# A change to a kernel

A Trainium2 kernel in Tile for eight cores. Each change is traced through the code before it is run; then its result is given, and at the end why.

## The inputs

From the reference program:

~~~python
D_MODEL = 1024
BATCH = 1
SEQ = 512
DEPTH = 1
D_MIX = D_MODEL
D_HGRN = D_MIX // 2
HGRN_HEAD_DIM = 128
HGRN_HEADS = D_HGRN // HGRN_HEAD_DIM
HGRN_CHUNK = 64
D_ATTN = D_MIX - D_HGRN
ATTN_HEAD_DIM = 64
ATTN_HEADS = D_ATTN // ATTN_HEAD_DIM
DILATED_PATTERNS = ((128, 1), (512, 4), (2048, 16))
D_IN_PROJ = 4 * D_HGRN + 3 * D_ATTN
N_EXPERTS = 32
TOP_K = 4
D_EXPERT = D_MODEL
SWIGLU_ALPHA = 1.702
SWIGLU_LIMIT = 7.0
MOE_BLOCK = 128
NORM_EPS = 1e-6
kernel_name = 'hymba_hgrn2_dilated_moe_block'
_drawn_inputs = setup_float32
def setup_float32(seed: int = 0) -> dict:
    key = jax.random.key(0)
    ks = jax.random.split(key, 16)
    f32 = jnp.float32
    nrm = lambda k, shape, scale: jax.random.normal(k, shape, f32) * scale
    return {
        'x': jax.random.normal(ks[0], (BATCH, SEQ, D_MODEL), f32),
        'norm1_g': 1.0 + nrm(ks[1], (DEPTH, D_MODEL), 0.02),
        'w_in': nrm(ks[2], (DEPTH, D_MODEL, D_IN_PROJ), D_MODEL ** -0.5),
        'hgrn_lb_logits': nrm(ks[3], (DEPTH + 1, D_HGRN), 0.5),
        'hgrn_norm_g': 1.0 + nrm(ks[4], (DEPTH, D_HGRN), 0.02),
        'attn_norm_g': 1.0 + nrm(ks[5], (DEPTH, D_ATTN), 0.02),
        'w_out': nrm(ks[6], (DEPTH, D_MIX, D_MODEL), D_MIX ** -0.5),
        'norm2_g': 1.0 + nrm(ks[7], (DEPTH, D_MODEL), 0.02),
        'router_w': nrm(ks[8], (DEPTH, D_MODEL, N_EXPERTS), D_MODEL ** -0.5),
        'router_b': nrm(ks[9], (DEPTH, N_EXPERTS), 0.01),
        'w_up': nrm(ks[10], (DEPTH, N_EXPERTS, D_MODEL, 2 * D_EXPERT), D_MODEL ** -0.5),
        'b_up': nrm(ks[11], (DEPTH, N_EXPERTS, 2 * D_EXPERT), 0.01),
        'w_down': nrm(ks[12], (DEPTH, N_EXPERTS, D_EXPERT, D_MODEL), D_EXPERT ** -0.5),
        'b_down': nrm(ks[13], (DEPTH, N_EXPERTS, D_MODEL), 0.01),
        'final_norm_g': 1.0 + nrm(ks[14], (D_MODEL,), 0.02),
    }
def setup_float32(seed=0):
    import zlib
    import numpy as np
    out = dict(_drawn_inputs(seed))
    spreads = {}
    factors = {'hgrn_norm_g': 3.163, 'b_up': 8.0, 'b_down': 8.0, 'final_norm_g': 2.872}
    for name, (base, spread) in spreads.items():
        noise = np.random.default_rng([zlib.crc32(name.encode()), seed]).standard_normal(out[name].shape)
        drawn = base * np.exp(spread * noise) if base else spread * noise
        out[name] = __import__('jax').numpy.asarray(drawn.astype(out[name].dtype))
    for name, factor in factors.items():
        out[name] = (out[name] * factor).astype(out[name].dtype)
    return out
def setup_inputs():
    return {k: jnp.asarray(v).astype(jnp.bfloat16) for k, v in setup_float32(0).items()}
~~~

## The kernel

This version passes the check below. Parts that the changes do not touch are left out, as marked.

~~~python
import numpy as np
import ml_dtypes
import concourse.bass as bass
import concourse.tile as tile
from concourse import mybir
F32 = mybir.dt.float32
BF16 = mybir.dt.bfloat16
F16 = mybir.dt.float16
U8 = mybir.dt.uint8
ALU = mybir.AluOpType
ACTF = mybir.ActivationFunctionType
AX = mybir.AxisListType
NP_BF16 = ml_dtypes.bfloat16
EPS = 1e-6
LOG_FLOOR = float(np.exp(-10.0))
P = 128
GROUPS = [list(range(8))]
def input_shard_spec():
    s8 = ("core_a", "core_b", "hbm")
    return {
        "w_up": (None, s8, None, None),
        "b_up": (None, s8, None),
        "w_down": (None, s8, None, None),
    }
def _consts():
    q = np.arange(P)[:, None]
    k = np.arange(P)[None, :]
    def logc(off):
        d = q - k + off
        c = ((d >= 0) & (d <= 128)).astype(np.float64)
        c += (d >= 0) & (d % 4 == 0)
        c += (d >= 0) & (d % 16 == 0)
        return np.where(c > 0, 8.0 * np.log(np.maximum(c, 1e-9)), -1e9)
    far, prev, diag = logc(256), logc(128), logc(0)
    amask = np.concatenate([far, far, prev, diag], axis=1).astype(np.float32)
    causal = (q <= k).astype(np.uint8)
    causal4 = np.tile(causal, (1, 4))
    ustrict = (q < k).astype(NP_BF16)
    ones = np.ones((P, P), NP_BF16)
    iota1 = np.tile(np.arange(1, P + 1)[None, :], (P, 1)).astype(NP_BF16)
    sel = np.zeros((P, 4, 64), NP_BF16)
    for p in range(P):
        for t in range(4):
            sel[p, t, t * 16 + p % 16] = 1
    ident = np.eye(P).astype(NP_BF16)
    cb = np.concatenate([ident, ustrict, ones, iota1, sel.reshape(P, 256)], axis=1)
    identf = np.eye(P).astype(np.float32)
    cf = np.concatenate([amask, identf], axis=1)
    return cb, cf, causal4
def kernel(tc, ins, outs):
    nc = tc.nc
    out = outs[0]
    V, S, G, T, SP = nc.vector, nc.scalar, nc.gpsimd, nc.tensor, nc.sync
# ... lines 54 to 56 left out
    cu_d = nc.inline_tensor(cu_np, name="cu")
    x_d = ins["x"][0]
    w_in_d = ins["w_in"][0]
    pid = nc.partition_id()
    import contextlib
    with contextlib.ExitStack() as es, nc.allow_non_contiguous_dma("small strided loads"), nc.allow_low_precision("16-bit pipeline"):
        wpool = es.enter_context(tc.sbuf_pool(name="wexp", bufs=2))
# ... lines 64 to 68 left out
        def ps(tag, shape, dt=F32, bufs=2):
            return ppool.tile(shape, dt, name=tag, tag=tag, bufs=bufs)
        S.preload_act_table_set("natural_log_exp_and_others")
        zw = cpool.tile([P, 128], BF16, name="zw")
        V.memset(zw[:], 0.0)
        cb = cpool.tile([P, 768], BF16, name="cbt")
        ident = cb[:, 0:128]
        ustrict = cb[:, 128:256]
        ones = cb[:, 256:384]
        iota1 = cb[:, 384:512]
        sel = cb[:, 512:768].rearrange("p (t c) -> p t c", t=4)
        identf = cpool.tile([P, P], F32, name="identf")
        identh = cpool.tile([P, P], F16, name="identh")
        xrT = cpool.tile([P, 8, 64], BF16, name="xrT")
        grow = cpool.tile([16, P], BF16, name="grow")
        gcol = cpool.tile([P, 16], F32, name="gcol")
        gcatf = gcol[:, 0:8]
        g2f = gcol[:, 8:16]
        rw = cpool.tile([P, 8, 32], BF16, name="rw")
        rwf = cpool.tile([P, 8, 32], F32, name="rwf")
        rbb = cpool.tile([64, 32], BF16, name="rbb")
        bdn = cpool.tile([32, 1024], BF16, name="bdn")
        bur = cpool.tile([32, 256], BF16, name="bur")
        bu = cpool.tile([P, 2, 32], F32, name="bu")
        x1 = cpool.tile([64, 1024], F32, name="x1")
        eps = cpool.tile([P, 1], F32, name="eps")
        mhalf = cpool.tile([P, 1], F32, name="mhalf")
        V.memset(eps[:], EPS)
        G.memset(mhalf[:], -0.5)
        def rsqrt_act(o, i, tmp):
            S.activation(tmp, i, ACTF.Ln, bias=eps[0 : i.shape[0], :])
            S.activation(o, tmp, ACTF.Exp, scale=-0.5)
        def rsqrt(o, i):
            G.tensor_scalar(o, i, EPS, None, ALU.add)
            G.tensor_tensor(o, o, mhalf[0 : o.shape[0], :], ALU.pow)
        mpool = mix.enter_context(tc.sbuf_pool(name="mix", bufs=1))
        xt = mpool.tile([P, 4, 1024], BF16, name="xt")
        w_in = mpool.tile([P, 8, 576], BF16, name="w_in")
        w_inh = w_in[:].bitcast(F16)
        cf = mpool.tile([P, 512], F32, name="cft")
        cu = mpool.tile([P, 512], U8, name="cut")
        g1 = mpool.tile([8, P], BF16, name="g1")
        lbl = mpool.tile([P, 2], BF16, name="lbl")
        w_out = wopool.tile([P, 8, 1024], BF16, name="w_out")
        S.dma_start(out=cb[:, 0:128], in_=cb_d[:, 0:128])
        S.dma_start(out=g1[:], in_=ins["norm1_g"][0].rearrange("(k p) -> k p", p=P))
# ... lines 115 to 122 left out
        G.dma_start(out=lbl[:], in_=ins["hgrn_lb_logits"][:, :].rearrange("l c -> c l")[bass.ds(head * 128, 128), :])
        G.dma_start(out=cf[:], in_=cf_d[:, 0:512])
        G.dma_start(out=cu[:], in_=cu_d[:, :])
        G.dma_start(out=grow[0:4, :], in_=ins["hgrn_norm_g"][0].rearrange("(k p) -> k p", p=P))
        G.dma_start(out=grow[4:8, :], in_=ins["attn_norm_g"][0].rearrange("(k p) -> k p", p=P))
        G.dma_start(out=grow[8:16, :], in_=ins["norm2_g"][0].rearrange("(k p) -> k p", p=P))
        G.dma_start(out=cb[:, 128:768], in_=cb_d[:, 128:768])
# ... lines 130 to 132 left out
        SP.dma_start(out=rw[:], in_=ins["router_w"][0].rearrange("(k p) c -> p k c", p=P))
        SP.dma_start(out=rbb[:], in_=ins["router_b"][:, :].broadcast_to([64, 32]))
        SP.dma_start(out=bdn[:], in_=ins["b_down"][0])
        SP.dma_start(out=bur[:], in_=ins["b_up"][0].rearrange("e (m c) -> (e m) c", m=8))
        wu, wd, wq, gates = [], [], [], []
        def alloc_expert(pu, pd_):
            wu.append(pu.tile([P, 8, 8, 256], BF16, name="wu", tag="wu"))
            wd.append(pd_.tile([P, 8, 1024], BF16, name="wd", tag="wd"))
# ... lines 141 to 144 left out
        def wdma(o, i):
            one = SP.dma_start(out=o, in_=i)
            if len(wq) >= 3:
                tc.add_manual_dep(one.ins, wq[-3].ins.name, sync_dep, reason="weight stream depth")
            if wq:
                tc.add_manual_dep(one.ins, wq[-1].ins.name, order_dep, reason="weight stream order")
            for n, after in gates:
                if len(wq) == n:
                    tc.add_manual_dep(one.ins, after.ins.name, sync_dep, reason="exchange first")
            wq.append(one)
        def load_up(e):
            uv = ins["w_up"][0, e].rearrange("(k p) c -> p k c", p=P)
            for j in range(8):
                wdma(wu[e][:, j, :, :], uv[:, :, j * 256 : (j + 1) * 256])
        def load_down(e):
            dv = ins["w_down"][0, e].rearrange("(k p) c -> p k c", p=P)
            for k in range(0, 8, 2):
                wdma(wd[e][:, k : k + 2, :], dv[:, k : k + 2, :])
        def load_expert(e):
            load_up(e)
            load_down(e)
        def warm(n, after=None):
            pw = ps("y", [P, 512])
            with contextlib.ExitStack() as st:
                if after is not None:
                    st.enter_context(tc.issue_after(after.ins))
                for _ in range(n):
                    T.matmul(pw[:], zw[:], zw[:].unsqueeze(1).broadcast_to([P, 4, 128]), start=True, stop=True)
        ssq = mpool.tile([P, 4], F32, name="ssq")
        r1 = mpool.tile([P, 4], F32, name="r1")
        lnt = mpool.tile([P, 4], F32, name="lnt")
        junk = mpool.tile([P, 1024], BF16, name="junk")
        g1f = mpool.tile([P, 8], F32, name="g1f")
        onesf = mpool.tile([P, P], F32, name="onesf")
        xT = mpool.tile([P, 8, 512], BF16, name="xT")
        V.memset(onesf[:], 1.0)
        V.tensor_copy(identf[:], ident)
        V.tensor_copy(identh[:], ident)
        pt = ps("tp", [P, 1024], BF16)
        T.transpose(pt[:, 0:8], g1[:], ident[0:8, 0:8])
        V.tensor_copy(g1f[:], pt[:, 0:8])
        warm(7)
        for c in range(4):
            S.activation(junk[:], xt[:, c, :], ACTF.Square, scale=1.0 / 32, accum_out=ssq[:, c : c + 1])
            pt = ps("tp", [P, 1024], BF16)
            for k in range(8):
                last_t = T.transpose(pt[:, k * 128 : (k + 1) * 128], xt[:, c, k * 128 : (k + 1) * 128], ident)
            warm(2 if c < 3 else 3, last_t)
            V.tensor_copy(xT[:, :, c * 128 : (c + 1) * 128], pt[:].rearrange("p (k t) -> p k t", k=8))
        rsqrt_act(r1[:], ssq[:], lnt[:])
        prb = ps("y", [P, 512])
        for c in range(4):
            dg = mpool.tile([P, P], F32, name="dg", tag="dg", bufs=2)
            V.tensor_scalar(dg[:], identf[:], r1[:, c : c + 1], None, ALU.mult)
            T.matmul(prb[:, c * 128 : (c + 1) * 128], onesf[:], dg[:], start=True, stop=True)
        rB = mpool.tile([P, 512], F32, name="rB")
        S.copy(rB[:], prb[:])
        def scale_w(eng, o, n):
            eng.tensor_tensor(w_inh[:, :, o : o + n], w_in[:, :, o : o + n], g1f[:].unsqueeze(2).broadcast_to([P, 8, n]), ALU.mult)
        G.tensor_tensor(w_inh[:, 0:4, 0:128], w_in[:, 0:4, 0:128], g1f[:, 0:4].unsqueeze(2).broadcast_to([P, 4, 128]), ALU.mult)
        V.tensor_tensor(w_inh[:, 4:8, 0:128], w_in[:, 4:8, 0:128], g1f[:, 4:8].unsqueeze(2).broadcast_to([P, 4, 128]), ALU.mult)
        scale_w(G, 128, 128)
        scale_w(G, 256, 128)
        scale_w(G, 384, 192)
        def proj(o):
            p_ = ps("mm", [P, 512], bufs=4)
            for k in range(8):
                T.matmul(p_[:], w_inh[:, k, o : o + 128], xT[:, k, :], start=k == 0, stop=k == 7)
            return p_
        lb = mpool.tile([P, 4], F32, name="lb")
        G.tensor_tensor(lb[:, 3:4], lbl[:, 1:2], lbl[:, 0:1], ALU.subtract)
        S.activation(lb[:, 3:4], lb[:, 3:4], ACTF.Exp)
        V.tensor_scalar(lb[:, 3:4], lb[:, 3:4], 1.0, None, ALU.add)
        V.reciprocal(lb[:, 0:1], lb[:, 3:4])
        V.tensor_scalar(lb[:, 1:2], lb[:, 0:1], -1.0, 1.0, ALU.mult, ALU.add)
        V.tensor_scalar(lb[:, 2:3], lb[:, 0:1], -1.0, None, ALU.add)
        lbf = mpool.tile([P, 1], F32, name="lbf")
        V.tensor_scalar(lbf[:], lb[:, 0:1], LOG_FLOOR, None, ALU.max)
        pf = proj(0)
        sig = mpool.tile([P, 512], F32, name="sig")
        lf = mpool.tile([P, 512], F32, name="lf")
        bb = mpool.tile([P, 512], F32, name="bb")
        V.tensor_tensor(sig[:], pf[:], rB[:], ALU.mult)
        S.activation(sig[:], sig[:], ACTF.Exp, scale=-1.0)
        S.activation(sig[:], sig[:], ACTF.Ln, bias=onesf[:, 0:1])
        S.activation(sig[:], sig[:], ACTF.Exp, scale=-1.0)
        S.activation(lf[:], sig[:], ACTF.Ln, scale=lb[:, 1:2], bias=lbf[:])
        V.tensor_tensor_scan(bb[:], onesf[:, 0:1].broadcast_to([P, 512]), lf[:], 0.0, ALU.mult, ALU.add)
        ksb = mpool.tile([P, 512], F16, name="ksb")
        G.tensor_scalar(ksb[:], sig[:], lb[:, 2:3], lb[:, 1:2], ALU.mult, ALU.add)
        pq = proj(128)
        qsb = mpool.tile([P, 512], F16, name="qsb")
        V.tensor_tensor(qsb[:], pq[:], rB[:], ALU.mult)
        pa = proj(256)
        aq = mpool.tile([64, 512], F16, name="aq")
        ak = mpool.tile([64, 512], F16, name="ak")
        V.tensor_tensor(aq[:], pa[0:64, :], rB[0:64, :], ALU.mult)
        V.tensor_tensor(ak[:], pa[64:128, :], rB[64:128, :], ALU.mult)
        vav = mpool.tile([P, 4, 128], F16, name="vav")
        gr = mpool.tile([P, 4, 64], F32, name="gr")
        sg = mpool.tile([P, 4, 64], F32, name="sg")
        for c2 in range(2):
            p_ = ps("mm", [P, 2, 256], bufs=4)
            for c in range(2):
                for k in range(8):
                    t0 = (c2 * 2 + c) * 128
                    T.matmul(p_[:, c, 0:192], xT[:, k, t0 : t0 + 128], w_inh[:, k, 384:576], start=k == 0, stop=k == 7)
            rb2 = r1[:, c2 * 2 : c2 * 2 + 2].unsqueeze(2)
            V.tensor_tensor(vav[:, c2 * 2 : c2 * 2 + 2, :], p_[:, :, 0:128], rb2.broadcast_to([P, 2, 128]), ALU.mult)
            V.tensor_tensor(gr[:, c2 * 2 : c2 * 2 + 2, :], p_[:, :, 128:192], rb2.broadcast_to([P, 2, 64]), ALU.mult)
        S.activation(sg[:], gr[:], ACTF.Exp, scale=-1.0)
        S.activation(sg[:], sg[:], ACTF.Ln, bias=onesf[:, 0:1])
        S.activation(sg[:], sg[:], ACTF.Exp, scale=-1.0)
        G.tensor_tensor(sg[:], sg[:], gr[:], ALU.mult)
        mx = mpool.tile([P, 4], F32, name="mx")
        rs = mpool.tile([P, 4], F32, name="rs")
        pao = ps("y", [P, 512])
        def attend(i):
            n = (i + 1) * 128
            pS = ps("mm", [P, 512], bufs=4)
            T.matmul(pS[:, 0:n], aq[:, i * 128 : (i + 1) * 128], ak[:, 0:n], start=True, stop=True)
            sb_ = mpool.tile([P, 512], F32, name="sS", tag="sS", bufs=2)
            V.tensor_tensor_reduce(sb_[:, 0:n], pS[:, 0:n], cf[:, 512 - n : 512], -0.125, 1e30, ALU.add, ALU.min, mx[:, i : i + 1])
            pb = mpool.tile([P, 512], F16, name="pb", tag="pb", bufs=2)
            S.activation(pb[:, 0:n], sb_[:, 0:n], ACTF.Exp, scale=-1.0, bias=mx[:, i : i + 1], accum_out=rs[:, i : i + 1])
            pt = ps("tp", [P, 512], F16)
            for j in range(i + 1):
                T.transpose(pt[:, j * 128 : (j + 1) * 128], pb[:, j * 128 : (j + 1) * 128], identh[:])
            pbT = mpool.tile([P, 512], F16, name="pbT", tag="pbT", bufs=2)
            V.tensor_copy(pbT[:, 0:n], pt[:, 0:n])
            for j in range(i + 1):
                T.matmul(pao[:, i * 64 : (i + 1) * 64], pbT[:, j * 128 : (j + 1) * 128], vav[:, j, 64:128], start=j == 0, stop=j == i)
        dd = mpool.tile([P, 512], F32, name="dd", tag="dd0")
        bv = bb[:].rearrange("p (n b) -> p n b", n=32)
        V.tensor_tensor(dd[:].rearrange("p (n b) -> p n b", n=32), bv, bv[:, :, 7:8].broadcast_to([P, 32, 16]), ALU.subtract)
        eq = mpool.tile([P, 512], F32, name="eq")
        ek = mpool.tile([P, 512], F32, name="ek")
# ... lines 282 to 286 left out
        nb = mpool.tile([P, 1], F32, name="nb")
        for B in (256, 128, 64, 32, 16):
            n = 512 // (2 * B)
            dd = mpool.tile([P, 512], F32, name="dd", tag="dd", bufs=2)
            pp = mpool.tile([P, 512], F16, name=f"pp{B}")
# ... lines 292 to 298 left out
            else:
                E = G if B in (32, 16) else V
# ... lines 301 to 308 left out
        pay = mpool.tile([P, 4, 132], F16, name="pay")
        V.reciprocal(rs[:], rs[:])
        rs8 = mpool.tile([P, 4], F32, name="rs8")
        V.tensor_scalar(rs8[:], rs[:], 0.125, None, ALU.mult)
        sa = mpool.tile([P, 4], F32, name="sa")
# ... lines 314 to 320 left out
        pd = ps("mm", [P, 512], bufs=4)
        po1 = ps("mm", [P, 512], bufs=4)
        po2 = ps("mm", [P, 512], bufs=4)
# ... lines 324 to 334 left out
        Ad = mpool.tile([P, 512], F16, name="Ad")
        A1 = mpool.tile([P, 512], F16, name="A1")
        A2 = mpool.tile([P, 256], F16, name="A2")
        G.memset(Ad[:], 0.0)
        V.copy_predicated(Ad[:], cu[:], pd[:])
        S.copy(A1[:], po1[:])
        S.copy(A2[:], po2[:, 0:256])
        payb = pay[:, :, 128:132].bitcast(BF16)
        rss = mpool.tile([P, 4], F32, name="rss")
        G.memset(pay[:, :, 130:132], 0.0)
        pho = ps("y", [P, 512])
        blk = {
            (0, 0): Ad[:, 0:128], (1, 1): Ad[:, 128:256], (2, 2): Ad[:, 256:384], (3, 3): Ad[:, 384:512],
            (0, 1): A2[:, 0:128], (2, 3): A2[:, 128:256],
            (0, 2): A1[:, 0:128], (0, 3): A1[:, 128:256], (1, 2): A1[:, 256:384], (1, 3): A1[:, 384:512],
        }
        for i in range(4):
            for s in range(i + 1):
                last_t = T.matmul(pho[:, i * 64 : (i + 1) * 64], blk[(s, i)], vav[:, s, 0:64], start=s == 0, stop=s == i)
        for i in range(4):
            S.activation(junk[:, 0:64], pho[:, i * 64 : (i + 1) * 64], ACTF.Square, scale=128.0**-0.5, accum_out=rss[:, i : i + 1])
        V.tensor_tensor(pay[:, :, 0:64], pho[:, 0:256].rearrange("p (c v) -> p c v", c=4), sg[:], ALU.mult)
        V.tensor_copy(payb[:, :, 0], rss[:])
        pay_done = V.tensor_tensor(payb[:, :, 1], rss[:], payb[:, :, 0], ALU.subtract)
        pt = ps("tp", [P, 1024], BF16)
        with tc.issue_after(last_t.ins):
            T.transpose(pt[:, 0:16], grow[:], ident[0:16, 0:16])
        V.tensor_copy(gcol[:], pt[:, 0:16])
        warm(8, last_t)
        orx = cpool.tile([64, 8, 132], F16, name="orx")
        with tc.collective(replica_groups=GROUPS, shared_outs=[orx[:]], sems=1) as cc_:
            (rv,) = cc_.sems
            inc = cc_.remote_dma_broadcast_einops(orx[:], pay[:], remote_sem=rv, rearrange="R (S j) t c -> S (t j) R c")
            cc_.wait_inc(rv, inc, acquire=[orx[:]])
        mix.close()
        epool = es.enter_context(tc.sbuf_pool(name="moe", bufs=1, reuse_waits="tile"))
        wu.append(epool.tile([P, 8, 8, 256], BF16, name="wu2"))
        mpool = epool
        G.tensor_tensor(rwf[:], rw[:], g2f.unsqueeze(2).broadcast_to([P, 8, 32]), ALU.mult)
        rh = cpool.tile([64, 4], F32, name="rh")
        rl = cpool.tile([64, 4], F32, name="rl")
        orb = orx[:, :, 128:132].bitcast(BF16)
        V.tensor_reduce(rh[:], orb[:, :, 0:2].rearrange("p (h t) o -> p h t o", t=2), AX.XY, ALU.add)
        rsqrt_act(rh[:], rh[:], rl[:])
        on = epool.tile([64, 512], F16, name="on", tag="tt")
        for h in range(4):
            V.tensor_scalar(on[:, h * 128 : (h + 1) * 128].rearrange("p (t v) -> p t v", t=2), orx[:, 2 * h : 2 * h + 2, 0:64], rh[:, h : h + 1], None, ALU.mult)
        onT = epool.tile([P, 8, 64], F16, name="onT")
        oa = epool.tile([64, 512], F16, name="oa", tag="sgm")
        V.tensor_copy(oa[:].rearrange("p (r v) -> p r v", r=8), orx[:, :, 64:128])
        for hf, src in ((1, oa), (0, on)):
            pt = ps("tp", [P, 512], F16)
# ... lines 387 to 389 left out
        s2 = cpool.tile([64, 4], F32, name="s2")
        x1T = epool.tile([P, 8, 64], F32, name="x1T", tag="x1T")
        x1h = epool.tile([P, 8, 64], F16, name="x1h")
        x1q = epool.tile([P, 8, 64], BF16, name="x1q", tag="x1q")
        py = ps("mm", [P, 512], bufs=4)
# ... lines 395 to 406 left out
        pt = ps("tp", [64, 1024], F16)
        for k in range(8):
            T.transpose(pt[:, k * 128 : (k + 1) * 128], x1h[:, k, :], identh[:])
        hall = [epool.tile([P, 4, 512], F16, name=f"hall{i}") for i in range(2)]
        h2p = [epool.tile([64, 512], F16, name=f"h2p{i}") for i in range(2)]
        V.tensor_scalar(h2p[0][:], pt[:, 0:512], s2[:, 2:3], None, ALU.mult)
        S.activation(h2p[1][:], pt[:, 512:1024], ACTF.Copy, scale=s2[:, 2:3])
        gall = epool.tile([P, 4, 32], F16, name="gall")
        with tc.collective(replica_groups=GROUPS, shared_outs=[hall[0][:], gall[:], hall[1][:]], sems=3) as cc_:
# ... lines 416 to 420 left out
            lg = epool.tile([64, 32], F32, name="lg")
            V.scalar_tensor_tensor(lg[:], pl[0:64, 0:32], s2[:, 2:3], rbb[:], ALU.mult, ALU.add)
            t8 = cpool.tile([64, 8], F32, name="t8")
            V.max(t8[:], lg[:])
            nm = cpool.tile([64, 4], F32, name="nm")
            V.tensor_scalar(nm[:, 0:1], t8[:, 0:1], -1.0, None, ALU.mult)
            ex = epool.tile([64, 32], F32, name="ex")
            S.activation(ex[:], lg[:], ACTF.Exp, bias=nm[:, 0:1])
            gt = epool.tile([64, 32], F32, name="gt")
            V.scalar_tensor_tensor(gt[:], lg[:], t8[:, 3:4], ex[:], ALU.is_ge, ALU.mult, accum_out=nm[:, 1:2])
            V.reciprocal(nm[:, 2:3], nm[:, 1:2])
            gth = cpool.tile([64, 32], F16, name="gth")
            gates_done = V.tensor_scalar(gth[:], gt[:], nm[:, 2:3], None, ALU.mult)
            ing = cc_.remote_dma_broadcast_einops(gall[:], gth[:], remote_sem=rg, repeat=spread, sizes={"t": 4})
            inw = cc_.remote_dma_broadcast_einops(hall[1][:], h2p[1][:], remote_sem=rw_, repeat=spread, sizes={"t": 4})
            cc_.wait_inc(rg, ing, acquire=[gall[:]])
            cc_.wait_inc(rv, inc, acquire=[hall[0][:]])
            cc_.wait_inc(rw_, inw, acquire=[hall[1][:]])
        wox.close()
        rpool = es.enter_context(tc.sbuf_pool(name="wd2", bufs=1, side="right", reuse_waits="tile"))
        wd.append(rpool.tile([P, 8, 1024], BF16, name="wd2"))
        gates += [(8, pay_done), (12, gates_done)]
        for e in range(3):
            load_expert(e)
        alloc_expert(wpool, wpool)
        tc.keep_in_program_order(S.preload_act_table_set("sigmoid_and_others"))
        gbT = mpool.tile([32, 64], F16, name="gbT")
        pt = ps("tp", [P, 512], F16)
        T.transpose(pt[0:32, 0:64], gth[:], identh[0:64, 0:64])
        V.tensor_copy(gbT[:], pt[0:32, 0:64])
        for hf in range(2):
            py = ps("mm", [P, 512], bufs=4)
            with tc.issue_after(last_r.ins):
                for k in range(4):
                    T.transpose(py[0:64, k * 128 : (k + 1) * 128], x1T[:, hf * 4 + k, :], identf[:])
            S.copy(x1[:, hf * 512 : (hf + 1) * 512], py[0:64, :])
            py = ps("mm", [P, 512], bufs=4)
            T.matmul(py[0:64, :], gbT[:], bdn[:, hf * 512 : (hf + 1) * 512], start=True, stop=True)
            V.tensor_tensor(x1[:, hf * 512 : (hf + 1) * 512], py[0:64, :], x1[:, hf * 512 : (hf + 1) * 512], ALU.add)
        pt = ps("tp", [P, 512], BF16)
        for pr_ in range(2):
            T.transpose(pt[:, pr_ * 32 : pr_ * 32 + 32], bur[:].rearrange("p (j t) -> p t j", t=2)[:, pr_, :], ident[0:32, 0:32])
        V.tensor_copy(bu[:], pt[:, 0:64].rearrange("p (t m) -> p t m", t=2))
        big = wpool.tile([P, 8, 4, 512], BF16, name="big", tag="wu")
        fgb = epool.tile([64, 1024], BF16, name="fgb")
        SP.dma_start(out=fgb[:], in_=ins["final_norm_g"][:].unsqueeze(0).broadcast_to([64, 1024]))
        gsp = epool.tile([P, 4, 4], F16, name="gsp")
        V.tensor_copy(gsp[:], gall[:, :, bass.ds(pid * 4, 4)])
        mk = epool.tile([P, 4, 4], BF16, name="mk")
        mp = epool.tile([P, 4, 4], BF16, name="mp")
        V.tensor_scalar(mk[:], gsp[:], 0.0, None, ALU.is_gt)
        V.memset(mp[:, 0, :], 0.0)
        for c in range(1, 4):
            V.tensor_tensor(mp[:, c, :], mp[:, c - 1, :], mk[:, c - 1, :], ALU.add)
        pp_ = ps("y", [P, 512])
        T.matmul(pp_[:, 0:16], ustrict, mk[:].rearrange("p c e -> p (c e)"), start=True, stop=False)
        T.matmul(pp_[:, 0:16], ones, mp[:].rearrange("p c e -> p (c e)"), start=False, stop=True)
        pos = epool.tile([P, 4, 4], F32, name="pos")
        V.scalar_tensor_tensor(pos[:].rearrange("p c e -> p (c e)"), pp_[:, 0:16], 1.0, mk[:].rearrange("p c e -> p (c e)"), ALU.add, ALU.mult)
        V.tensor_tensor(mp[:, 0, :], mp[:, 3, :], mk[:, 3, :], ALU.add)
        T.matmul(pp_[:, 32:36], ones, mp[:, 0, :], start=True, stop=True)
        cnt = epool.tile([P, 4], mybir.dt.int32, name="cnt")
        V.tensor_scalar(cnt[:], pp_[:, 32:36], 1.0, 128.0, ALU.max, ALU.min)
        why = "clamped to 1..128 on the vector engine"
        engs = (mybir.EngineType.PE, mybir.EngineType.Activation, mybir.EngineType.DVE)
        _, nv = nc.values_load_multi_w_load_instructions(cnt[0:1, 0:4], engines=engs, min_val=1, max_val=128, skip_runtime_bounds_check_because=why)
        shp = {}
        for eng in (T, S, V):
            regs = [eng.shape_register(e) for e in range(4)]
            one = eng.move_shape(regs, [[(1, nv[e])] for e in range(4)])
            shp[eng] = (regs, one)
        def dyn(eng, e, ap):
            return ap.shape_from_register(shp[eng][0][e])
        Ss = epool.tile([P, 4, 4, 128], BF16, name="Ss", tag="Ss")
        for e in range(4):
            for c in range(4):
                V.tensor_scalar(Ss[:, c, e, :], iota1, pos[:, c, e : e + 1], None, ALU.is_equal)
        XT = []
        def gather(e):
            XT.append(epool.tile([P, 8, 128], BF16, name="XT", tag="XT", bufs=2))
            for kh in range(2):
                pg = ps("mm", [P, 512], bufs=4)
                for k in range(4):
                    for c in range(4):
                        T.matmul(dyn(T, e, pg[:, k * 128 : (k + 1) * 128]), hall[kh][:, c, k * 128 : (k + 1) * 128], dyn(T, e, Ss[:, c, e, :]), start=c == 0, stop=c == 3)
                for k in range(4):
                    kk = kh * 4 + k
                    src = pg[:, k * 128 : (k + 1) * 128]
                    if k % 2 == 0:
                        V.tensor_scalar(dyn(V, e, XT[e][:, kk, :]), dyn(V, e, src), g2f[:, kk : kk + 1], None, ALU.mult)
                    else:
                        S.activation(dyn(S, e, XT[e][:, kk, :]), dyn(S, e, src), ACTF.Copy, scale=g2f[:, kk : kk + 1])
        hold = [tc.issue_after(one.ins) for _, one in shp.values()]
        for h_ in hold:
            es.enter_context(h_)
        gather(0)
        pgs = ps("y", [P, 512])
        gs = epool.tile([P, 4], F32, name="gs")
        STt = epool.tile([P, 4, 512], BF16, name="STt")
        for e in range(4):
            for c in range(4):
                T.matmul(pgs[:, e : e + 1], Ss[:, c, e, :], gsp[:, c, e : e + 1], start=c == 0, stop=c == 3)
            pt = ps("tp", [P, 512], BF16)
            for c in range(4):
                T.transpose(pt[:, c * 128 : (c + 1) * 128], Ss[:, c, e, :], ident)
            S.copy(STt[:, e, :], pt[:])
        V.tensor_copy(gs[:], pgs[:, 0:4])
        ggs = [epool.tile([P, 4, 128], BF16, name=f"gg{i}") for i in range(2)]
        lls = [epool.tile([P, 4, 128], BF16, name=f"ll{i}") for i in range(2)]
        for t_ in ggs + lls:
            G.memset(t_[:], 0.0)
        Ysb = epool.tile([P, 4, 1024], BF16, name="Ysb")
        pre = hall
        def early(i):
            hf, c = divmod(i, 4)
            py = ps("mm", [P, 512], bufs=4)
            for e in range(3):
                T.matmul(py[:], STt[:, e, c * 128 : (c + 1) * 128], Ysb[:, e, hf * 512 : (hf + 1) * 512], start=e == 0, stop=e == 2)
            if i % 2 == 0:
                V.tensor_copy(pre[hf][:, c, :], py[:])
            else:
                S.copy(pre[hf][:, c, :], py[:])
        for e in range(4):
            if e == 1:
                load_expert(3)
            uv = wu[e][:].rearrange("p m k (j t) -> p k m t j", t=2)
            hid = epool.tile([P, 8, 128], BF16, name="hid", tag="hid", bufs=2)
            for mg in range(2):
                pgl = ps("mm", [P, 512], bufs=4)
                pli = ps("mm", [P, 512], bufs=4)
                for m in range(4):
                    if e == 3:
                        early(mg * 4 + m)
                    for t_, pt_ in ((0, pgl), (1, pli)):
                        for k in range(8):
                            T.matmul(dyn(T, e, pt_[:, m * 128 : (m + 1) * 128]), uv[:, k, mg * 4 + m, t_, :], dyn(T, e, XT[e][:, k, :]), start=k == 0, stop=k == 7)
                gg, ll = ggs[mg], lls[mg]
                sgm = epool.tile([P, 4, 128], BF16, name="sgm", tag="sgm")
                for m in range(4):
                    col = e * 8 + mg * 4 + m
                    V.tensor_scalar(dyn(V, e, gg[:, m, :]), dyn(V, e, pgl[:, m * 128 : (m + 1) * 128]), bu[:, 0, col : col + 1], 7.0, ALU.add, ALU.min)
                    V.tensor_scalar(dyn(V, e, ll[:, m, :]), dyn(V, e, pli[:, m * 128 : (m + 1) * 128]), bu[:, 1, col : col + 1], 7.0, ALU.add, ALU.min)
                S.activation(sgm[:], gg[:], ACTF.Sigmoid, scale=1.702)
                tt = epool.tile([P, 4, 128], BF16, name="tt", tag="tt")
                V.tensor_scalar(tt[:], ll[:], -7.0, 1.0, ALU.max, ALU.add)
                V.tensor_tensor(tt[:], gg[:], tt[:], ALU.mult)
                V.tensor_tensor(hid[:, mg * 4 : (mg + 1) * 4, :], tt[:], sgm[:], ALU.mult)
            if e < 3:
                gather(e + 1)
            pys = [ps("y", [P, 512]) for _ in range(2)]
            for m in range(8):
                for hf in range(2):
                    T.matmul(pys[hf][:], hid[:, m, :], wd[e][:, m, hf * 512 : (hf + 1) * 512], start=m == 0, stop=m == 7)
            V.tensor_scalar(Ysb[:, e, 0:512], pys[0][:], gs[:, e : e + 1], None, ALU.mult)
            S.activation(Ysb[:, e, 512:1024], pys[1][:], ACTF.Copy, scale=gs[:, e : e + 1])
        tc.keep_in_program_order(S.preload_act_table_set("natural_log_exp_and_others"))
        x2 = epool.tile([64, 1024], F32, name="x2", tag="Ss")
        s3 = epool.tile([64, 4], F32, name="s3")
        jk = epool.tile([64, 512], BF16, name="jk", tag="x1q")
        of = epool.tile([64, 1024], BF16, name="of", tag="x1T")
        ysb = [big[:, 4, :, :], big[:, 5, :, :]]
        yrx = [big[:, 0, :, :], big[:, 1, :, :]]
        with tc.collective(replica_groups=GROUPS, shared_outs=yrx, sems=2) as cc_:
            incs = []
            for hf in range(2):
                for c in range(4):
                    py = ps("mm", [P, 512], bufs=4)
                    cols = slice(hf * 512, (hf + 1) * 512)
                    last_t = T.matmul(py[:], STt[:, 3, c * 128 : (c + 1) * 128], Ysb[:, 3, cols], start=True, stop=c % 2 == 0)
                    if c % 2 == 0:
                        V.tensor_tensor(ysb[hf][:, c, :], py[:], pre[hf][:, c, :], ALU.add)
# ... lines 592 to 596 left out
            for hf in range(2):
                cc_.wait_inc(cc_.sems[hf], incs[hf], acquire=[yrx[hf]])
        for hf in range(2):
            cols = slice(hf * 512, (hf + 1) * 512)
            py = ps("mm", [P, 512], bufs=4)
# ... lines 602 to 616 left out
        SP.dma_start(out=out[0].rearrange("(t p) d -> p t d", p=P), in_=fin)
~~~

## The check

Each version is built for the chip and then run in the instruction-level simulator with its race detector on. The run must end, and the outputs must be finite and agree with the reference within bounds. A version can fail by a data race, a semaphore race, a deadlock, NaN or inf, wrong values, a read of memory that it has not written, or a refusal by the build. The simulator fills memory that was never written with NaN and refuses most reads of bytes that still belong to an earlier tile. Tile gives a tile its slot at its first write; tiles of one tag take their slots in the order in which the code first writes them, while other ready work may be reordered; a deadlock over slots is found when the kernel is built.

## Change 1, to the kernel above

~~~diff
--- before.py
+++ after.py
@@ -7,11 +7,13 @@
 BF16 = mybir.dt.bfloat16
 F16 = mybir.dt.float16
 U8 = mybir.dt.uint8
+I32 = mybir.dt.int32
 ALU = mybir.AluOpType
 ACTF = mybir.ActivationFunctionType
 AX = mybir.AxisListType
 NP_BF16 = ml_dtypes.bfloat16
 EPS = 1e-6
+CAP = 128
 LOG_FLOOR = float(np.exp(-10.0))
 P = 128
 GROUPS = [list(range(8))]
@@ -37,7 +39,7 @@
     causal4 = np.tile(causal, (1, 4))
     ustrict = (q < k).astype(NP_BF16)
     ones = np.ones((P, P), NP_BF16)
-    iota1 = np.tile(np.arange(1, P + 1)[None, :], (P, 1)).astype(NP_BF16)
+    iota1 = np.tile(np.where(np.arange(P) < CAP, np.arange(1, P + 1), -1)[None, :], (P, 1)).astype(NP_BF16)
     sel = np.zeros((P, 4, 64), NP_BF16)
     for p in range(P):
         for t in range(4):
@@ -190,15 +192,8 @@
             for k in range(8):
                 last_t = T.transpose(pt[:, k * 128 : (k + 1) * 128], xt[:, c, k * 128 : (k + 1) * 128], ident)
             warm(2 if c < 3 else 3, last_t)
-            V.tensor_copy(xT[:, :, c * 128 : (c + 1) * 128], pt[:].rearrange("p (k t) -> p k t", k=8))
+            (S.copy if c == 3 else V.tensor_copy)(xT[:, :, c * 128 : (c + 1) * 128], pt[:].rearrange("p (k t) -> p k t", k=8))
         rsqrt_act(r1[:], ssq[:], lnt[:])
-        prb = ps("y", [P, 512])
-        for c in range(4):
-            dg = mpool.tile([P, P], F32, name="dg", tag="dg", bufs=2)
-            V.tensor_scalar(dg[:], identf[:], r1[:, c : c + 1], None, ALU.mult)
-            T.matmul(prb[:, c * 128 : (c + 1) * 128], onesf[:], dg[:], start=True, stop=True)
-        rB = mpool.tile([P, 512], F32, name="rB")
-        S.copy(rB[:], prb[:])
         def scale_w(eng, o, n):
             eng.tensor_tensor(w_inh[:, :, o : o + n], w_in[:, :, o : o + n], g1f[:].unsqueeze(2).broadcast_to([P, 8, n]), ALU.mult)
         G.tensor_tensor(w_inh[:, 0:4, 0:128], w_in[:, 0:4, 0:128], g1f[:, 0:4].unsqueeze(2).broadcast_to([P, 4, 128]), ALU.mult)
@@ -221,6 +216,13 @@
         lbf = mpool.tile([P, 1], F32, name="lbf")
         V.tensor_scalar(lbf[:], lb[:, 0:1], LOG_FLOOR, None, ALU.max)
         pf = proj(0)
+        prb = ps("y", [P, 512])
+        for c in range(4):
+            dg = mpool.tile([P, P], F32, name="dg", tag="dg", bufs=2)
+            V.tensor_scalar(dg[:], identf[:], r1[:, c : c + 1], None, ALU.mult)
+            T.matmul(prb[:, c * 128 : (c + 1) * 128], onesf[:], dg[:], start=True, stop=True)
+        rB = mpool.tile([P, 512], F32, name="rB")
+        S.copy(rB[:], prb[:])
         sig = mpool.tile([P, 512], F32, name="sig")
         lf = mpool.tile([P, 512], F32, name="lf")
         bb = mpool.tile([P, 512], F32, name="bb")
@@ -234,7 +236,7 @@
         G.tensor_scalar(ksb[:], sig[:], lb[:, 2:3], lb[:, 1:2], ALU.mult, ALU.add)
         pq = proj(128)
         qsb = mpool.tile([P, 512], F16, name="qsb")
-        V.tensor_tensor(qsb[:], pq[:], rB[:], ALU.mult)
+        S.copy(qsb[:], pq[:])
         pa = proj(256)
         aq = mpool.tile([64, 512], F16, name="aq")
         ak = mpool.tile([64, 512], F16, name="ak")
@@ -256,6 +258,9 @@
         S.activation(sg[:], sg[:], ACTF.Ln, bias=onesf[:, 0:1])
         S.activation(sg[:], sg[:], ACTF.Exp, scale=-1.0)
         G.tensor_tensor(sg[:], sg[:], gr[:], ALU.mult)
+        G.tensor_tensor(sg[:], sg[:], r1[:].unsqueeze(2).broadcast_to([P, 4, 64]), ALU.mult)
+        rq = mpool.tile([P, 4], F32, name="rq")
+        G.tensor_scalar(rq[:], r1[:], 128.0**-0.5, None, ALU.mult)
         mx = mpool.tile([P, 4], F32, name="mx")
         rs = mpool.tile([P, 4], F32, name="rs")
         pao = ps("y", [P, 512])
@@ -352,7 +357,7 @@
             for s in range(i + 1):
                 last_t = T.matmul(pho[:, i * 64 : (i + 1) * 64], blk[(s, i)], vav[:, s, 0:64], start=s == 0, stop=s == i)
         for i in range(4):
-            S.activation(junk[:, 0:64], pho[:, i * 64 : (i + 1) * 64], ACTF.Square, scale=128.0**-0.5, accum_out=rss[:, i : i + 1])
+            S.activation(junk[:, 0:64], pho[:, i * 64 : (i + 1) * 64], ACTF.Square, scale=rq[:, i : i + 1], accum_out=rss[:, i : i + 1])
         V.tensor_tensor(pay[:, :, 0:64], pho[:, 0:256].rearrange("p (c v) -> p c v", c=4), sg[:], ALU.mult)
         V.tensor_copy(payb[:, :, 0], rss[:])
         pay_done = V.tensor_tensor(payb[:, :, 1], rss[:], payb[:, :, 0], ALU.subtract)
@@ -360,7 +365,7 @@
         with tc.issue_after(last_t.ins):
             T.transpose(pt[:, 0:16], grow[:], ident[0:16, 0:16])
         V.tensor_copy(gcol[:], pt[:, 0:16])
-        warm(8, last_t)
+        warm(5, last_t)
         orx = cpool.tile([64, 8, 132], F16, name="orx")
         with tc.collective(replica_groups=GROUPS, shared_outs=[orx[:]], sems=1) as cc_:
             (rv,) = cc_.sems
@@ -439,7 +444,7 @@
         wox.close()
         rpool = es.enter_context(tc.sbuf_pool(name="wd2", bufs=1, side="right", reuse_waits="tile"))
         wd.append(rpool.tile([P, 8, 1024], BF16, name="wd2"))
-        gates += [(8, pay_done), (12, gates_done)]
+        gates += [(9, pay_done), (14, gates_done)]
         for e in range(3):
             load_expert(e)
         alloc_expert(wpool, wpool)
@@ -467,23 +472,23 @@
         gsp = epool.tile([P, 4, 4], F16, name="gsp")
         V.tensor_copy(gsp[:], gall[:, :, bass.ds(pid * 4, 4)])
         mk = epool.tile([P, 4, 4], BF16, name="mk")
-        mp = epool.tile([P, 4, 4], BF16, name="mp")
         V.tensor_scalar(mk[:], gsp[:], 0.0, None, ALU.is_gt)
-        V.memset(mp[:, 0, :], 0.0)
-        for c in range(1, 4):
-            V.tensor_tensor(mp[:, c, :], mp[:, c - 1, :], mk[:, c - 1, :], ALU.add)
         pp_ = ps("y", [P, 512])
-        T.matmul(pp_[:, 0:16], ustrict, mk[:].rearrange("p c e -> p (c e)"), start=True, stop=False)
-        T.matmul(pp_[:, 0:16], ones, mp[:].rearrange("p c e -> p (c e)"), start=False, stop=True)
+        for c in range(4):
+            for d in range(c):
+                T.matmul(pp_[:, c * 4 : c * 4 + 4], ones, mk[:, d, :], start=d == 0, stop=False)
+            T.matmul(pp_[:, c * 4 : c * 4 + 4], ustrict, mk[:, c, :], start=c == 0, stop=True)
+        for c in range(4):
+            T.matmul(pp_[:, 32:36], ones, mk[:, c, :], start=c == 0, stop=c == 3)
         pos = epool.tile([P, 4, 4], F32, name="pos")
         V.scalar_tensor_tensor(pos[:].rearrange("p c e -> p (c e)"), pp_[:, 0:16], 1.0, mk[:].rearrange("p c e -> p (c e)"), ALU.add, ALU.mult)
-        V.tensor_tensor(mp[:, 0, :], mp[:, 3, :], mk[:, 3, :], ALU.add)
-        T.matmul(pp_[:, 32:36], ones, mp[:, 0, :], start=True, stop=True)
-        cnt = epool.tile([P, 4], mybir.dt.int32, name="cnt")
-        V.tensor_scalar(cnt[:], pp_[:, 32:36], 1.0, 128.0, ALU.max, ALU.min)
+        cnt = epool.tile([P, 5], I32, name="cnt")
+        V.tensor_scalar(cnt[:, 0:4], pp_[:, 32:36], 1.0, float(CAP), ALU.max, ALU.min)
+        V.tensor_reduce(cnt[:, 4:5], pp_[:, 32:36], AX.X, ALU.max)
         why = "clamped to 1..128 on the vector engine"
         engs = (mybir.EngineType.PE, mybir.EngineType.Activation, mybir.EngineType.DVE)
-        _, nv = nc.values_load_multi_w_load_instructions(cnt[0:1, 0:4], engines=engs, min_val=1, max_val=128, skip_runtime_bounds_check_because=why)
+        _, nv = nc.values_load_multi_w_load_instructions(cnt[0:1, 0:4], engines=engs, min_val=1, max_val=CAP, skip_runtime_bounds_check_because=why)
+        most = nc.values_load(cnt[0:1, 4:5], min_val=0, max_val=512, skip_runtime_bounds_check_because="a count of 512 tokens")
         shp = {}
         for eng in (T, S, V):
             regs = [eng.shape_register(e) for e in range(4)]
@@ -530,7 +535,7 @@
         for t_ in ggs + lls:
             G.memset(t_[:], 0.0)
         Ysb = epool.tile([P, 4, 1024], BF16, name="Ysb")
-        pre = hall
+        pre = [big[:, 6, :, :], big[:, 7, :, :]]
         def early(i):
             hf, c = divmod(i, 4)
             py = ps("mm", [P, 512], bufs=4)
@@ -540,6 +545,67 @@
                 V.tensor_copy(pre[hf][:, c, :], py[:])
             else:
                 S.copy(pre[hf][:, c, :], py[:])
+        def spill():
+            bu_ = big[:, 2:6, :, :].rearrange("p m b c -> p m (b c)").rearrange("p m (k c) -> p m k c", k=8)
+            w_ = bu_.rearrange("p m k (j t) -> p k m t j", t=2)
+            wdx = wpool.tile([P, 8, 1024], BF16, name="wd", tag="wd")
+            gsx = epool.tile([P, 1], F32, name="gsx")
+            xt_ = epool.tile([P, 8, 128], BF16, name="XT", tag="XT", bufs=2)
+            stx = epool.tile([P, 512], BF16, name="x1q", tag="x1q")
+            hid = epool.tile([P, 8, 128], BF16, name="hid", tag="hid", bufs=2)
+            tmp = [epool.tile([P, 4, 128], BF16, name=n_, tag=n_) for n_ in ("sgm", "tt")]
+            with tc.For_i(0, -(-512 // CAP) - 1, 1):
+                V.tensor_scalar(pos[:], pos[:], -float(CAP), None, ALU.add)
+                for e in range(4):
+                    uv = ins["w_up"][0, e].rearrange("(k p) c -> p k c", p=P)
+                    dv = ins["w_down"][0, e].rearrange("(k p) c -> p k c", p=P)
+                    SP.dma_start(out=wdx[:], in_=dv)
+                    for c in range(4):
+                        V.tensor_scalar(Ss[:, c, 0, :], iota1, pos[:, c, e : e + 1], None, ALU.is_equal)
+                    for kh in range(2):
+                        pg = ps("mm", [P, 512], bufs=4)
+                        for k in range(4):
+                            for c in range(4):
+                                T.matmul(pg[:, k * 128 : (k + 1) * 128], hall[kh][:, c, k * 128 : (k + 1) * 128], Ss[:, c, 0, :], start=c == 0, stop=c == 3)
+                        V.tensor_tensor(xt_[:, kh * 4 : kh * 4 + 4, :], pg[:].rearrange("p (k s) -> p k s", k=4), g2f[:, kh * 4 : kh * 4 + 4].unsqueeze(2).broadcast_to([P, 4, 128]), ALU.mult)
+                    pgx = ps("y", [P, 512])
+                    pt = ps("tp", [P, 512], BF16)
+                    for c in range(4):
+                        T.matmul(pgx[:, 0:1], Ss[:, c, 0, :], gsp[:, c, e : e + 1], start=c == 0, stop=c == 3)
+                        T.transpose(pt[:, c * 128 : (c + 1) * 128], Ss[:, c, 0, :], ident)
+                    V.tensor_copy(gsx[:], pgx[:, 0:1])
+                    V.tensor_copy(stx[:], pt[:])
+                    for mg in range(2):
+                        pgl = ps("mm", [P, 512], bufs=4)
+                        pli = ps("mm", [P, 512], bufs=4)
+                        for m in range(4):
+                            j = (mg * 4 + m) * 256
+                            SP.dma_start(out=bu_[:, m, :, :], in_=uv[:, :, j : j + 256])
+                        for m in range(4):
+                            col = e * 8 + mg * 4 + m
+                            ms = slice(m * 128, (m + 1) * 128)
+                            for t_, pt_ in ((0, pgl), (1, pli)):
+                                for k in range(8):
+                                    T.matmul(pt_[:, ms], w_[:, k, m, t_, :], xt_[:, k, :], start=k == 0, stop=k == 7)
+                            V.tensor_scalar(ggs[0][:, m, :], pgl[:, ms], bu[:, 0, col : col + 1], 7.0, ALU.add, ALU.min)
+                            V.tensor_scalar(lls[0][:, m, :], pli[:, ms], bu[:, 1, col : col + 1], 7.0, ALU.add, ALU.min)
+                        swiglu(ggs[0], lls[0], hid[:, mg * 4 : (mg + 1) * 4, :], tmp)
+                    for hf in range(2):
+                        py = ps("y", [P, 512])
+                        for m in range(8):
+                            T.matmul(py[:], hid[:, m, :], wdx[:, m, hf * 512 : (hf + 1) * 512], start=m == 0, stop=m == 7)
+                        V.tensor_scalar(Ysb[:, 3, hf * 512 : (hf + 1) * 512], py[:], gsx[:], None, ALU.mult)
+                    for hf in range(2):
+                        for c in range(4):
+                            py = ps("mm", [P, 512], bufs=4)
+                            T.matmul(py[:], stx[:, c * 128 : (c + 1) * 128], Ysb[:, 3, hf * 512 : (hf + 1) * 512], start=True, stop=True)
+                            V.tensor_tensor(pre[hf][:, c, :], py[:], pre[hf][:, c, :], ALU.add)
+        def swiglu(gg, ll, o, tmp=None):
+            sgm, tt = tmp or [epool.tile([P, 4, 128], BF16, name=n_, tag=n_) for n_ in ("sgm", "tt")]
+            S.activation(sgm[:], gg[:], ACTF.Sigmoid, scale=1.702)
+            V.tensor_scalar(tt[:], ll[:], -7.0, 1.0, ALU.max, ALU.add)
+            V.tensor_tensor(tt[:], gg[:], tt[:], ALU.mult)
+            V.tensor_tensor(o, tt[:], sgm[:], ALU.mult)
         for e in range(4):
             if e == 1:
                 load_expert(3)
@@ -555,18 +621,16 @@
                         for k in range(8):
                             T.matmul(dyn(T, e, pt_[:, m * 128 : (m + 1) * 128]), uv[:, k, mg * 4 + m, t_, :], dyn(T, e, XT[e][:, k, :]), start=k == 0, stop=k == 7)
                 gg, ll = ggs[mg], lls[mg]
-                sgm = epool.tile([P, 4, 128], BF16, name="sgm", tag="sgm")
                 for m in range(4):
                     col = e * 8 + mg * 4 + m
                     V.tensor_scalar(dyn(V, e, gg[:, m, :]), dyn(V, e, pgl[:, m * 128 : (m + 1) * 128]), bu[:, 0, col : col + 1], 7.0, ALU.add, ALU.min)
                     V.tensor_scalar(dyn(V, e, ll[:, m, :]), dyn(V, e, pli[:, m * 128 : (m + 1) * 128]), bu[:, 1, col : col + 1], 7.0, ALU.add, ALU.min)
-                S.activation(sgm[:], gg[:], ACTF.Sigmoid, scale=1.702)
-                tt = epool.tile([P, 4, 128], BF16, name="tt", tag="tt")
-                V.tensor_scalar(tt[:], ll[:], -7.0, 1.0, ALU.max, ALU.add)
-                V.tensor_tensor(tt[:], gg[:], tt[:], ALU.mult)
-                V.tensor_tensor(hid[:, mg * 4 : (mg + 1) * 4, :], tt[:], sgm[:], ALU.mult)
+                swiglu(gg, ll, hid[:, mg * 4 : (mg + 1) * 4, :])
             if e < 3:
                 gather(e + 1)
+            else:
+                with tc.If(most > CAP):
+                    spill()
             pys = [ps("y", [P, 512]) for _ in range(2)]
             for m in range(8):
                 for hf in range(2):
~~~

### Trace

1. Hunks in order.
- `I32`, `CAP = 128`, and `iota1` rebuilt with `np.where(np.arange(P) < CAP, ...)`: one constant table.
- The evacuation of `pt` into `xT` for `c == 3` goes to `S.copy`. The `prb`/`dg`/`rB` block moves below `pf = proj(0)`: tag "y", tag "dg", rB.
- `qsb` becomes `S.copy(qsb[:], pq[:])`. `sg` gains a product with `r1`; new `rq` [P,4]; the Square scale becomes `rq[:, i : i + 1]`.
- `warm(5, last_t)`; gates at 9 and 14.
- `mp` removed; prefix counts are made by matmuls into `pp_`; `cnt` has 5 columns; new register value `most`.
- `pre` moves from `hall` to `big[:, 6]` and `big[:, 7]`.
- New `spill()` with `For_i`, tags wd, XT, x1q, hid, sgm, tt, y, mm, tp; new `swiglu`; `tc.If(most > CAP)` at e = 3.

2. Iota. With CAP = 128 the condition holds for all of 0..127, so the table is still 1..128. bfloat16 holds every integer up to 128. Nothing changes in the data.

3. `xT` on ScalarE. It reads PSUM bf16 and writes SBUF bf16, and ScalarE may read any dtype from PSUM. `junk`/`ssq` for c = 3 is earlier on the same engine and touches other bytes. `proj` reads all of `xT[:, k, :]`, so it depends on both writers, and Tile makes that wait.

4. Moved `prb`. Could the order of tag "y" lock up? The "y" tiles in this stretch are the `pw` tiles of `warm`, then `prb`, then `pao`. `pf` uses "mm", and its reader `V.tensor_tensor(sig[:], pf[:], rB[:], ALU.mult)` follows `S.copy(rB[:], prb[:])` in the code. `dg` needs `r1` and `identf`, and the prb matmul needs `onesf` and `dg`. Nothing that prb waits for waits on the reader of pf. The first read of rB comes after its write. Closed.

5. Dropping rB from q. Is the result still normalised? `pho[:, i*64...]` is `blk(s, i).T @ vav`, so its partition is the query token within chunk i. q enters the pairwise scores linearly, and those scores are linear in pho. The stored value is therefore the true one divided by `r1[:, i]`. The payload is `pho * sg`, and sg is now multiplied by `r1[:].unsqueeze(2)`, indexed by [token partition, chunk, column], the same layout as `gr`, which uses `r1[:, c2 * 2 : ...]`. That restores the factor once. The mean square is Square(rq * pho) with rq = r1 * 128**-0.5, which is r1² pho² / 128, again correct. The lines that use qsb are partly left out, but no printed line outside the score path reads it. Attention uses aq and ak, which still take rB. The magnitude of q changes by the RMS of x, near 1 for normal x, so fp16 has room.

6. Legality of those ops. `G.tensor_tensor(sg, sg, r1 broadcast)` and `G.tensor_scalar(rq, r1, ...)` have SBUF operands only. GpSimd writes sg twice in a row on identical partitions, and Tile orders the dependency. `rq` is fp32 [P,1] as the activation scale, a pointer operand that the Trainium skill's ScalarE page allows. rq is written before the Square reads it.

7. Gates. Each expert has 8 up and 4 down transfers. Index 9 is the second down piece of expert 0; index 14 is the third up piece of expert 1. Could a gated transfer be needed by what gates it? `pay_done` depends on the mixing phase, `gates_done` on the router; neither reads wu or wd. Index 14 still exists (36 transfers before expert 3). No cycle. `warm(5)` only shortens a filler.

8. Prefix counts in one bank. For c = 0 the inner loop is empty and ustrict runs with start=True, stop=True. For c = 1, ones·mk0 starts and ustrict·mk1 stops. For c = 3, ones with mk0 (start), mk1 and mk2, then ustrict with mk3. The old form added ones·mp[c], mp[c] being the sum of mk[0..c-1]: the same totals. Does a later start damage earlier columns? The PSUM page of the Trainium skill says that `first_mm` clears bits of the whole bank and not data, and harm comes only to a group still open. Each group here ends before the next begins, and TensorE matmuls run in program order. The groups share one tile and are issued in code order with equal readiness, so no interleaving appears. Columns 32:36 follow likewise: ones with mk0..mk3, the total count.

9. `cnt`. `tensor_scalar` writes columns 0:4; `V.tensor_reduce(cnt[:, 4:5], pp_[:, 32:36], AX.X, ALU.max)` reads one PSUM input and writes int32 to SBUF. It reduces along the free axis, and it is a max of counts up to 512, exact in fp32. It is no sum, and `allow_low_precision` is open anyway. `most` is loaded from `cnt[0:1, 4:5]` without an engine list, after that write. All old reads of `mp` are gone from the printed lines.

10. `pre` in `big`. Slots of tag "wu" in wpool (bufs=2): the first experts, then wu3, then `big`. wu3's first write is `load_expert(3)` at e = 1; big's first write is now `early(0)` at e = 3. The order matches the code. The slot that big needs belonged to an expert finished before e = 3. Both tiles are 8*4*512*2 = 8*8*256*2 = 32768 bytes. early writes i = 0..7, so hf 0..1 and c 0..3: both planes are fully written before they are read. Planes 0, 1 are yrx and 4, 5 ysb, disjoint from 6, 7. dtype changes from fp16 to bf16; the odd-c lines are left out. fp16 with bf16 matmul operands already occurs in printed code (`hall` with `Ss`). The rounding of a bf16 partial sum is of the same order as that of ysb, also bf16.

11. Does the collective endanger planes of big? The remote writes of the collective on `yrx` target planes 0 and 1, declared in `shared_outs`; spill touches planes 2..7 only. No overlap between these.

12. Slots in spill. wdx: the wd tag's earlier holder other than wd3 was finished before e = 3 (the earliest allocations are left out). hid: e0, e1, e2, e3 alternate, so spill's hid takes e2's slot, and e3's hid, still to be read by the `pys` matmuls, is kept. XT: spill takes XT2's slot. sgm and tt: bufs=1, and the last main tiles are consumed by swiglu. x1q: 1024 bytes against 8*64*2 = 1024; jk comes after. Tag "y": `pys` is created after the If. No tile needed later holds a slot that spill needs.

13. What spill overwrites. `Ss[:, c, 0, :]`: gathers, pgs and STt are all earlier. `ggs[0]`/`lls[0]`: consumed. `Ysb[:, 3]`: rewritten by the main code after the If. `hall` is no longer overwritten by early, so spill may read it. `big[:, 2:6]` views as [P,4,8,256]: 2048 elements split as 8*256. ysb planes 4, 5 are written later.

14. Trips: For_i(0, 3, 1). pos falls by 128 each trip: 129..256 become 1..128 on trip 0, 257..384 on trip 1, 385..512 on trip 2. Unselected tokens go from 0 to -128 and never match. Each trip adds to `pre`, one PSUM and one SBUF input. Is the block taken? Mean load is 512*4/32 = 64, and the old code dropped beyond 128 yet passed, which makes a larger count unlikely. Correct either way.

15. Control flow. `swiglu` is defined after spill but before the call. The branch is on a value present on every engine. No shape register is used after it. The held `issue_after` contexts stay open and add same-engine NoSync edges to earlier instructions; a build refusal over edges that cross a block cannot be shown from the lines. Sigmoid in the block uses the set preloaded earlier.

16. Space: mp (32 bytes) leaves, gsx and rq are tiny, and cnt grows by 4 bytes. No sum needed.

17. Weighing. No printed line gives a certain fault. The riskiest access is `early` writing `big` while wu3 and the spill share wpool slots; it closes on wu3's first write at `load_expert(3)`, e = 1, and on planes 6 and 7 being separate from yrx and ysb. The remaining doubt is how the builder treats a loop inside an If with tiles first written there. The forecast is a pass.

Verdict before the run: it passes the check (chance of passing: 75 in 100).

### Result

The version passed the check.

## Why change 1 passed

A near version deadlocked:

~~~text
concourse.bass_interp.DeadlockException: Deadlock detected!
Tile hid_1924 (needed by I-1853, BassTileConditionalBlock from kernel.py::632) is waiting for a slot of tag 'hid' (without tag= or offset=, a tile's tag is its name) of pool 'moe' (bufs=2); only 1 of that tag's slots is held (by hid_1652), but this control-flow block can't start until as many are free as its body uses.
If the tiles on a line above must be live at the same time, raise bufs= for their tag or give some of them another tag.
Core 0, ins I-2943, InstMatmult from kernel.py::637 deadlocked waiting for instruction I-2908, InstMatmult from kernel.py::595 to start in instruction I-2943
[cut]
~~~

From that version to this one (the hunks that bear on the fault; 3 others are left out):

~~~diff
--- before.py
+++ after.py
@@ -551,4 +551,8 @@
             wdx = wpool.tile([P, 8, 1024], BF16, name="wd", tag="wd")
             gsx = epool.tile([P, 1], F32, name="gsx")
+            xt_ = epool.tile([P, 8, 128], BF16, name="XT", tag="XT", bufs=2)
+            stx = epool.tile([P, 512], BF16, name="x1q", tag="x1q")
+            hid = epool.tile([P, 8, 128], BF16, name="hid", tag="hid", bufs=2)
+            tmp = [epool.tile([P, 4, 128], BF16, name=n_, tag=n_) for n_ in ("sgm", "tt")]
             with tc.For_i(0, -(-512 // CAP) - 1, 1):
                 V.tensor_scalar(pos[:], pos[:], -float(CAP), None, ALU.add)
@@ -572,7 +575,5 @@
                         T.transpose(pt[:, c * 128 : (c + 1) * 128], Ss[:, c, 0, :], ident)
                     V.tensor_copy(gsx[:], pgx[:, 0:1])
-                    stx = epool.tile([P, 512], BF16, name="x1q", tag="x1q")
                     V.tensor_copy(stx[:], pt[:])
-                    hid = epool.tile([P, 8, 128], BF16, name="hid", tag="hid", bufs=2)
                     for mg in range(2):
                         pgl = ps("mm", [P, 512], bufs=4)
~~~

The place where the near version broke was tag `hid`, with `bufs=2`, in the `tc.If(most > CAP)` block. When that block is reached, the main `hid` of e = 3 is still live: the `pys` matmuls after the block read `hid[:, m, :]`. One slot is therefore free.

The message states the deciding rule: the block "can't start until as many are free as its body uses". The near version called `epool.tile(... tag="hid", bufs=2)` inside `for e in range(4)`, making four tiles per loop body. The message reports one slot held, by hid_1652, and the block still waiting for hid_1924, so the body must have claimed both slots. The held one is freed only by matmuls after the block, which gives the cycle. That hid_1652 is the e = 3 tile is likely; the message does not say so.

The passing version makes `hid` once, before `with tc.For_i(...)`, and all passes reuse it, so the body needs one slot, and one is free. `xt_`, `stx` and `tmp` are made before the loop too (of these, the printed hunks show only the old `stx` line inside it), but the printed part of the message names only `hid`; whether hoisting `hid` alone would pass is not run.

The weights are protected too: the last `wd` holder, expert 3, is not the slot the spill's single `wdx` needs.

On a chip. No chip run of this version is shown, and a pass in the simulator leaves that open.

The trace in hindsight. Step 12 decided it: one spill `hid` beside the live e = 3 tile. It did not state the block-entry rule or name the hoisting as what keeps the demand at one.

The counts of step 7 hold: indices 8 to 11 are the down pieces of expert 0, so index 9 is the second of them, and index 14 is the third up piece of expert 1.

In step 15, "No shape register is used after it" stands: in the printed lines `dyn` is used only before the block. Its doubt about `issue_after` edges is settled by the pass, as is step 17's about the loop. Steps 5, 10 and 12 leaned on left-out lines.

To carry over. When a conditional block or loop is added that makes pool tiles, count per tag the slots its body claims against those free at entry, treating tiles read after the block as held.
